# PSUM pool use by the norm reductions interleaved with the output projection and the FFN up-projection

A Trainium2 kernel in Tile, reviewed for correctness before it was run.

## The reference

~~~python
import math
import jax, jax.numpy as jnp
from jax import lax
import numpy as np
D_MODEL = 2048
BATCH = 1
SEQ = 512
DEPTH = 1
CHUNK = 64
Q_BLOCK = 128
HEAD_DIM = 64
D_MIX = D_MODEL
N_GROUPS = 4
GROUP_W = D_MIX // N_GROUPS
SB_HEADS = GROUP_W // HEAD_DIM
SB_WINDOW = 1024
DIFF_HEADS = GROUP_W // (2 * HEAD_DIM)
DIFF_WINDOW = 1024
LRU_BLOCKS = 8
LRU_BW = GROUP_W // LRU_BLOCKS
LRU_C = 8.0
LRU_CONV = 4
SC_CONV = 3
D_FF = 2 * D_MODEL
FFN_CONV = 3
N_BUCKETS = 32
MAX_DISTANCE = 128
N_IN_BLOCKS = 11
IN_COLS = N_IN_BLOCKS * GROUP_W
NORM_EPS = 1e-6
NEG_INF = -1e30
kernel_name = "hybrid_parallel_group_stream_encoder"
def rms_norm(x, g):
    xf = x.astype(jnp.float32)
    y = xf * lax.rsqrt(jnp.mean(xf * xf, axis=-1, keepdims=True) + NORM_EPS)
    return (y * g.astype(jnp.float32)).astype(x.dtype)
def causal_dwconv(x, w):
    K = w.shape[0]
    S = x.shape[1]
    xp = jnp.pad(x, ((0, 0), (K - 1, 0), (0, 0)))
    y = xp[:, 0:S] * w[0]
    for k in range(1, K):
        y = y + xp[:, k:k + S] * w[k]
    return y
def t5_bucket(rel):
    nb = N_BUCKETS // 2
    max_exact = nb // 2
    ret = jnp.where(rel > 0, nb, 0)
    n = jnp.abs(rel)
    large = max_exact + (jnp.log(jnp.maximum(n, 1).astype(jnp.float32) / max_exact)
                         / math.log(MAX_DISTANCE / max_exact) * (nb - max_exact)).astype(jnp.int32)
    large = jnp.minimum(large, nb - 1)
    return ret + jnp.where(n < max_exact, n, large)
def stick_breaking_attention(q, k, v):
    Bsz, H, S, d = q.shape
    nb = S // Q_BLOCK
    span = SB_WINDOW + Q_BLOCK
    nkb = span // Q_BLOCK
    scale = d ** -0.5
    kp = jnp.pad(k, ((0, 0), (0, 0), (SB_WINDOW, 0), (0, 0)))
    vp = jnp.pad(v, ((0, 0), (0, 0), (SB_WINDOW, 0), (0, 0)))
    rel = (jnp.arange(span) - SB_WINDOW)[None, :] - jnp.arange(Q_BLOCK)[:, None]
    band = (rel < 0) & (rel >= -SB_WINDOW)
    tri = (jnp.arange(Q_BLOCK)[:, None] > jnp.arange(Q_BLOCK)[None, :]).astype(jnp.float32)
    qb = q.reshape(Bsz, H, nb, Q_BLOCK, d).transpose(2, 0, 1, 3, 4)
    def block(args):
        qi, i = args
        ki = lax.dynamic_slice_in_dim(kp, i * Q_BLOCK, span, axis=2)
        vi = lax.dynamic_slice_in_dim(vp, i * Q_BLOCK, span, axis=2)
        kpos = i * Q_BLOCK - SB_WINDOW + jnp.arange(span)
        allowed = band & (kpos >= 0)[None, :]
        z = jnp.einsum('bhqd,bhkd->bhqk', qi, ki).astype(jnp.float32) * scale
        log_keep = jnp.where(allowed, jax.nn.log_sigmoid(-z), 0.0)
        lk = log_keep.reshape(Bsz, H, Q_BLOCK, nkb, Q_BLOCK)
        within = jnp.einsum('bhqnj,js->bhqns', lk, tri)
        tot = jnp.sum(lk, axis=-1)
        later_blocks = lax.cumsum(tot, axis=3, reverse=True) - tot
        after = (within + later_blocks[..., None]).reshape(Bsz, H, Q_BLOCK, span)
        w = jnp.where(allowed, jnp.exp(jax.nn.log_sigmoid(z) + after), 0.0)
        return jnp.einsum('bhqk,bhkd->bhqd', w.astype(vi.dtype), vi)
    out = lax.map(block, (qb, jnp.arange(nb)))
    return out.transpose(1, 2, 0, 3, 4).reshape(Bsz, H, S, d)
def differential_attention(q, k, v, rel_bias, lam, subln_g, lam_init):
    Bsz, H, _, S, d = q.shape
    nb = S // Q_BLOCK
    span = DIFF_WINDOW + Q_BLOCK
    scale = d ** -0.5
    kp = jnp.pad(k, ((0, 0), (0, 0), (0, 0), (DIFF_WINDOW, 0), (0, 0)))
    vp = jnp.pad(v, ((0, 0), (0, 0), (DIFF_WINDOW, 0), (0, 0)))
    a_key = jnp.arange(span) - DIFF_WINDOW
    a_qry = jnp.arange(Q_BLOCK)
    rel = a_key[None, :] - a_qry[:, None]
    bias = rel_bias.astype(jnp.float32)[t5_bucket(rel)]
    bias = bias.transpose(2, 0, 1)[None, :, None]
    kc = (a_key // CHUNK)[None, :]
    qc = (a_qry // CHUNK)[:, None]
    band = (kc <= qc) & (kc >= qc - DIFF_WINDOW // CHUNK)
    qb = q.reshape(Bsz, H, 2, nb, Q_BLOCK, d).transpose(3, 0, 1, 2, 4, 5)
    def block(args):
        qi, i = args
        ki = lax.dynamic_slice_in_dim(kp, i * Q_BLOCK, span, axis=3)
        vi = lax.dynamic_slice_in_dim(vp, i * Q_BLOCK, span, axis=2)
        kpos = i * Q_BLOCK - DIFF_WINDOW + jnp.arange(span)
        allowed = band & (kpos >= 0)[None, :]
        logits = jnp.einsum('bhmqd,bhmkd->bhmqk', qi, ki).astype(jnp.float32) * scale
        p = jax.nn.softmax(jnp.where(allowed, logits + bias, NEG_INF), axis=-1)
        attn = p[:, :, 0] - lam * p[:, :, 1]
        return jnp.einsum('bhqk,bhke->bhqe', attn.astype(vi.dtype), vi)
    out = lax.map(block, (qb, jnp.arange(nb)))
    out = out.transpose(1, 2, 0, 3, 4).reshape(Bsz, H, S, 2 * d)
    return rms_norm(out, subln_g) * (1.0 - lam_init)
def rg_lru_branch(xb, gate, conv_w, conv_b, w_gate, b_gate, lam):
    Bsz, S, W = xb.shape
    xc = (causal_dwconv(xb, conv_w) + conv_b).astype(jnp.float32)
    xblk = xc.reshape(Bsz, S, LRU_BLOCKS, LRU_BW)
    g = jnp.einsum('bsnc,gncd->gbsnd', xblk, w_gate.astype(jnp.float32)).reshape(2, Bsz, S, W)
    g = jax.nn.sigmoid(g + b_gate.astype(jnp.float32)[:, None, None, :])
    r, i = g[0], g[1]
    log_a = -LRU_C * r * jax.nn.softplus(-lam.astype(jnp.float32))
    a = jnp.exp(log_a)
    b = jnp.sqrt(-jnp.expm1(2.0 * log_a)) * (i * xc)
    def combine(left, right):
        a1, b1 = left
        a2, b2 = right
        return a1 * a2, a2 * b1 + b2
    _, h = lax.associative_scan(combine, (a, b), axis=1)
    return (h * jax.nn.gelu(gate.astype(jnp.float32), approximate=True)).astype(xb.dtype)
def conv_geglu_ffn(h, w_up, conv_w, w_down):
    u = causal_dwconv(h @ w_up, conv_w)
    g, up = jnp.split(u, 2, axis=-1)
    return (jax.nn.gelu(g, approximate=True) * up) @ w_down
def setup_inputs(seed: int = 0) -> dict:
    key = jax.random.key(seed)
    ks = jax.random.split(key, 17)
    f32 = jnp.float32
    nrm = lambda k, s: jax.random.normal(k, s, dtype=f32)
    u = jax.random.uniform(ks[11], (DEPTH, GROUP_W), dtype=f32, minval=0.9, maxval=0.999)
    a0 = u ** (1.0 / LRU_C)
    return {
        "x": nrm(ks[0], (BATCH, SEQ, D_MODEL)),
        "norm_gains": 1.0 + 0.01 * nrm(ks[1], (DEPTH, 4, D_MODEL)),
        "w_in": nrm(ks[2], (DEPTH, D_MODEL, IN_COLS)) * D_MODEL ** -0.5,
        "w_out": nrm(ks[3], (DEPTH, D_MIX, D_MODEL)) * D_MIX ** -0.5,
        "rel_bias": 0.5 * nrm(ks[4], (N_BUCKETS, DIFF_HEADS)),
        "diff_lambda": 0.1 * nrm(ks[5], (DEPTH, 4, HEAD_DIM)),
        "diff_subln_g": 1.0 + 0.01 * nrm(ks[6], (DEPTH, 2 * HEAD_DIM)),
        "lru_conv_w": nrm(ks[7], (DEPTH, LRU_CONV, GROUP_W)) * LRU_CONV ** -0.5,
        "lru_conv_b": 0.01 * nrm(ks[8], (DEPTH, GROUP_W)),
        "lru_w_gate": nrm(ks[9], (DEPTH, 2, LRU_BLOCKS, LRU_BW, LRU_BW)) * LRU_BW ** -0.5,
        "lru_b_gate": 0.01 * nrm(ks[10], (DEPTH, 2, GROUP_W)),
        "lru_lambda": jnp.log(a0) - jnp.log1p(-a0),
        "sc_conv_w": nrm(ks[12], (DEPTH, SC_CONV, GROUP_W)) * SC_CONV ** -0.5,
        "ffn_w_up": nrm(ks[13], (DEPTH, D_MODEL, 2 * D_FF)) * D_MODEL ** -0.5,
        "ffn_conv_w": nrm(ks[14], (DEPTH, FFN_CONV, 2 * D_FF)) * FFN_CONV ** -0.5,
        "ffn_w_down": nrm(ks[15], (DEPTH, D_FF, D_MODEL)) * D_FF ** -0.5,
    }
def reference(x, norm_gains, w_in, w_out, rel_bias, diff_lambda, diff_subln_g,
              lru_conv_w, lru_conv_b, lru_w_gate, lru_b_gate, lru_lambda,
              sc_conv_w, ffn_w_up, ffn_conv_w, ffn_w_down):
    Bsz, S, _ = x.shape
    for l in range(DEPTH):
        lam_init = 0.8 - 0.6 * math.exp(-0.3 * l)
        h = rms_norm(x, norm_gains[l, 0])
        (sb_q, sb_k, sb_v, df_q, df_k, df_v,
         lru_x, lru_g, sc_b, sc_c, sc_x) = jnp.split(h @ w_in[l], N_IN_BLOCKS, axis=-1)
        to_heads = lambda t: t.reshape(Bsz, S, SB_HEADS, HEAD_DIM).transpose(0, 2, 1, 3)
        y_sb = stick_breaking_attention(to_heads(sb_q), to_heads(sb_k), to_heads(sb_v))
        y_sb = y_sb.transpose(0, 2, 1, 3).reshape(Bsz, S, GROUP_W)
        to_pairs = lambda t: t.reshape(Bsz, S, DIFF_HEADS, 2, HEAD_DIM).transpose(0, 2, 3, 1, 4)
        lv = diff_lambda[l].astype(jnp.float32)
        lam = jnp.exp(jnp.sum(lv[0] * lv[1])) - jnp.exp(jnp.sum(lv[2] * lv[3])) + lam_init
        dv = df_v.reshape(Bsz, S, DIFF_HEADS, 2 * HEAD_DIM).transpose(0, 2, 1, 3)
        y_df = differential_attention(to_pairs(df_q), to_pairs(df_k), dv, rel_bias, lam,
                                      diff_subln_g[l], lam_init)
        y_df = y_df.transpose(0, 2, 1, 3).reshape(Bsz, S, GROUP_W)
        y_lru = rg_lru_branch(lru_x, lru_g, lru_conv_w[l], lru_conv_b[l],
                              lru_w_gate[l], lru_b_gate[l], lru_lambda[l])
        y_sc = sc_b * causal_dwconv(sc_c * sc_x, sc_conv_w[l])
        mixed = jnp.concatenate([y_sb, y_df.astype(x.dtype), y_lru, y_sc], axis=-1) @ w_out[l]
        x = x + rms_norm(mixed, norm_gains[l, 1])
        h = rms_norm(x, norm_gains[l, 2])
        x = x + rms_norm(conv_geglu_ffn(h, ffn_w_up[l], ffn_conv_w[l], ffn_w_down[l]),
                         norm_gains[l, 3])
    return x
_drawn_inputs = setup_inputs
def setup_inputs(seed=0):
    import zlib
    import numpy as np
    out = dict(_drawn_inputs(seed))
    spreads = {}
    factors = {'norm_gains': 3.023,
     'diff_subln_g': 64.0,
     'lru_conv_b': 15.893,
     'lru_b_gate': 64.0,
     'diff_lambda': 2.903}
    for name, (base, spread) in spreads.items():
        noise = np.random.default_rng([zlib.crc32(name.encode()), seed]).standard_normal(out[name].shape)
        drawn = base * np.exp(spread * noise) if base else spread * noise
        out[name] = __import__('jax').numpy.asarray(drawn.astype(out[name].dtype))
    for name, factor in factors.items():
        out[name] = (out[name] * factor).astype(out[name].dtype)
    return out
~~~

## The kernel before

This version deadlocked:

~~~text
DeadlockException: Deadlock detected!
Tile ub_7630 (needed by I-7631, InstMemset from kernel.py::727) is waiting for a slot of tag 'ub' (without tag= or offset=, a tile's tag is its name) of pool 'ubp' (bufs=8); all of that tag's slots are held by ub_6733, ub_6742, ub_6751, ub_6760, ub_7060, ub_7069, ub_7078, ub_7087.
Tile w_hi_6347 (needed by I-6350, InstTensorCopy from kernel.py::76) is waiting for a slot of tag 'w_hi' (without tag= or offset=, a tile's tag is its name) of pool 'wp' (bufs=3); all of that tag's slots are held by w_hi_6214, w_hi_6287, w_hi_6317.
Tile pa_6237 (needed by I-6238, InstMatmult from kernel.py::676) is waiting for a slot of tag 'pa' (without tag= or offset=, a tile's tag is its name) of pool 'pa' (bufs=4); all of that tag's slots are held by pa_6149, pa_6150, pa_6151, pa_6152.
Tile w_raw_6457 (needed by I-6460, InstDMACopy from kernel.py::75) is waiting for a slot of tag 'w_raw' (without tag= or offset=, a tile's tag is its name) of pool 'wp' (bufs=3); all of that tag's slots are held by w_raw_6346, w_raw_6376, w_raw_6406.
If the tiles on a line above must be live at the same time, raise bufs= for their tag or give some of them another tag.
  line 982, in kernel: with tile.TileContext(nc) as tc:
~~~

Parts that the change does not touch are left out, as marked.

~~~python
from contextlib import ExitStack
import numpy as np
import concourse.bass as bass
import concourse.tile as tile
from concourse import mybir
from concourse._compat import with_exitstack
F32 = mybir.dt.float32
F32R = mybir.dt.float32r
AF = mybir.ActivationFunctionType
ALU = mybir.AluOpType
PSUM = bass.MemoryType.PSUM
DRAM = bass.MemoryType.DRAM
P = 128
S = 512
D = 2048
KT = D // P
FF = 2 * D
EPS = 1e-6
AHEAD = 1000000
NORM2_AT = 40
ALL = slice(0, S)
HALVES = (slice(0, S // 2), slice(S // 2, S))
NEG = -1e30
LAM_INIT = 0.8 - 0.6
PC = {}
# ... lines 26 to 30 left out
NPAR = _n
CI, CT, C1, CH = 0, 128, 256, 384
NCON = CH + 640
KB = {0: (0, 512), 1: (512, 384), 3: (896, 128), 2: (1024, 256)}
BANKS = ((0, 512, (0,)), (512, 512, (1, 3)), (1024, 256, (2,)))
@with_exitstack
def trunk(ctx: ExitStack, tc: tile.TileContext, xT, params, consts, wgate, w_in, w_out, w_up0, w_up, w_dn, out):
    nc = tc.nc
    V, A, G, T = nc.vector, nc.scalar, nc.gpsimd, nc.tensor
    ctx.enter_context(tc.manual_schedule(engines={mybir.EngineType.PE}))
    const = ctx.enter_context(tc.tile_pool(name="const", bufs=1))
    act = ctx.enter_context(tc.tile_pool(name="act", bufs=1))
    wp = ctx.enter_context(tc.tile_pool(name="wp", bufs=3))
    dram = ctx.enter_context(tc.tile_pool(name="dram", bufs=1, space=DRAM))
    mm = ctx.enter_context(tc.tile_pool(name="mm", bufs=4, space=PSUM))
    pa = ctx.enter_context(tc.tile_pool(name="pa", bufs=4, space=PSUM))
    def mm_tile():
        return mm.tile([P, S], F32, name="mm")
    def pa_tile():
        return pa.tile([P, S], F32, name="pa")
    par = const.tile([P, NPAR], F32, name="par")
    with tc.high_priority(offset=AHEAD):
        nc.sync.dma_start(out=par[:, 0:64], in_=params[:, 0:64])
    con = const.tile([P, CH], F32, name="con")
    eps = const.tile([P, 1], F32, name="eps")
# ... lines 56 to 64 left out
    def chunk(src, pieces=1, place=None):
        with tc.high_priority(offset=AHEAD):
            raw = wp.tile([P, 2, S], F32, name="w_raw")
            if place is None:
                hi = wp.tile([P, 2, S], F32R, name="w_hi")
                lo = wp.tile([P, 2, S], F32R, name="w_lo")
# ... lines 71 to 90 left out
    def matmul3(ps, sh, sl, mh, ml, first, last):
        T.matmul(ps, lhsT=sh, rhs=mh, start=first, stop=False)
        T.matmul(ps, lhsT=sh, rhs=ml, start=False, stop=False)
        T.matmul(ps, lhsT=sl, rhs=mh, start=False, stop=last)
    def group(chunks, hi, lo, order, evac, pool_tile=mm_tile, ts=ALL, before=None, tokens_out=False):
        n = len(chunks)
        w = ts.stop - ts.start
# ... lines 98 to 145 left out
    def order_act(ins):
        for i in held_back:
            if i.name != ins.ins.name:
                tc.add_manual_dep(ins.ins, i.name, mybir.DependencyInfo(
                    mybir.DependencyClass.NoSync, mybir.DependencyReason.DATA), reason="table sets")
        return ins
    def quads(name, dt):
        return [act.tile([P, 4, S], dt, name=f"{name}{q}") for q in range(4)]
# ... lines 154 to 156 left out
    y_d = [dram.tile([P, S], F32, name=f"y_d{k}") for k in range(KT)]
    x1_d = [dram.tile([P, 4, S], F32, name=f"x1_d{q}") for q in range(4)]
    g_d = [dram.tile([P, S], F32, name=f"g_d{k}") for k in range(FF // P)]
    f_d = dram.tile([4, 640], F32, name="f_d")
    rows_d = [dram.tile([P, 640], F32, name=f"rows_d{h}") for h in range(4)]
    with ExitStack() as ph:
        big = ph.enter_context(tc.tile_pool(name="big", bufs=19))
        t2p = ph.enter_context(tc.tile_pool(name="t2p", bufs=8))
        t5p = ph.enter_context(tc.tile_pool(name="t5p", bufs=6))
        ph1 = ph.enter_context(tc.tile_pool(name="ph1", bufs=1))
        sm = ph.enter_context(tc.tile_pool(name="sm", bufs=4))
        def t2(dt=F32):
            return t2p.tile([P, S], dt, name="t2")
        def t515():
            return t2p.tile([P, 515], F32, name="t515", bufs=2)
        def t5(dt=F32):
            return t5p.tile([P, 1280], dt, name="t5")
        def big_tile(dt=F32):
            return big.tile([P, S], dt, name="big")
        def value_tile():
            return ph1.tile([P, S], F32, name="vd", bufs=4)
# ... lines 178 to 196 left out
        tri_r = const.tile([P, P], F32R, name="tri_r")
        ones_r = const.tile([P, P], F32R, name="ones_r")
        rstd0 = ph1.tile([P, S], F32, name="rstd0")
        rcol = ph1.tile([P, 4], F32, name="rcol")
# ... lines 201 to 207 left out
        def norm0():
            ps = pa_tile()
            T.matmul(ps, lhsT=ones, rhs=ssum, start=True, stop=True)
            with tc.high_priority(offset=AHEAD):
                rstd_of(ps, D, rstd0, t2)
        def norm0_columns():
            ps = pa_tile()
            for tb in range(4):
                T.matmul(ps[:, tb:tb + 1], lhsT=rstd0[:, tb * P:(tb + 1) * P], rhs=ident[:, 0:1],
# ... lines 217 to 249 left out
        negb = ph1.tile([P, 8], F32, name="negb")
# ... lines 251 to 253 left out
        sp8 = ph1.tile([P, 4], F32, name="sp8")
        nsp8 = ph1.tile([P, 4], F32, name="nsp8")
        la_e = ph1.tile([P, 4], F32, name="la_e")
        la_s = ph1.tile([P, 4], F32, name="la_s")
        la_q = ph1.tile([P, 4], F32, name="la_q")
        la_m = ph1.tile([P, 4], F32, name="la_m")
# ... lines 260 to 274 left out
        lm = ph1.tile([P, 2], F32, name="lm")
        lmp = ph1.tile([P, 128], F32, name="lmp")
# ... lines 277 to 282 left out
        lam = ph1.tile([P, 1], F32, name="lam")
        V.scalar_tensor_tensor(out=lam, in0=lm[:, 0:1], scalar=LAM_INIT, in1=lm[:, 1:2],
                               op0=ALU.add, op1=ALU.subtract)
        gsub = ph1.tile([P, 1], F32, name="gsub")
        V.tensor_scalar(out=gsub, in0=pc("sub_g"), scalar1=1.0 - LAM_INIT, scalar2=0.0,
                        op0=ALU.mult, op1=ALU.add)
        def lru(pair, xs, gs):
# ... lines 290 to 306 left out
            def gates(b):
                xc = keep[b]
                sig = []
                for gi in range(2):
                    ps = pa_tile()
                    T.matmul(ps, lhsT=wg[gi][:, b, :], rhs=xc, start=True, stop=True)
                    e = big_tile()
# ... lines 314 to 344 left out
        TT = {}
        def bias_values():
# ... lines 347 to 349 left out
            for c0, cw in ((0, 512), (512, 128)):
                ps = pa_tile()
                T.matmul(ps[0:4, 0:cw], lhsT=par[0:32, PC["rel"]:PC["rel"] + 4], rhs=onehot[:, c0:c0 + cw],
                         start=True, stop=True)
# ... lines 354 to 357 left out
        def bias_load(h):
            TT[h] = (ph1.tile([P, S], F32, name="TT0") if h == 0 else
# ... lines 360 to 364 left out
        LOW, HIGH = slice(0, 64), slice(64, 128)
# ... lines 366 to 397 left out
        def pair_tile():
            return ph1.tile([P, 8, 2, 64], F32R, name="vs", bufs=4)
        def v_group(g, evac):
            in_group(g, evac, tokens_out=True)
        def stick(t0, pr, e, qk, vs):
# ... lines 403 to 409 left out
            def logits(bank):
# ... lines 411 to 413 left out
                sp, ls, sh, sl = (st[n] for n in ("sp", "ls", "sh", "sl"))
                z = pa_tile()
                for kb in kbs:
                    off, w = KB[kb]
# ... lines 418 to 432 left out
            def sums(bank):
                c0, cw, kbs = BANKS[bank]
                cum = pa_tile()
                todo = []
                for part in (st["sh"], st["sl"]):
# ... lines 438 to 456 left out
            def values():
                o = pa_tile()
                for kb, low in ((0, 0), (0, 1), (1, 1), (2, 1), (3, 1), (1, 0), (2, 0), (3, 0)):
                    cs = slice(KB[kb][0], KB[kb][0] + KB[kb][1])
# ... lines 461 to 473 left out
            for n, bank in enumerate((1, 2, 0)):
                at(t0 + n, lambda bank=bank: logits(bank))
            for n, bank in enumerate((2, 1, 0)):
                at(t0 + 7 + n, lambda bank=bank: sums(bank))
            at(t0 + 9, weights)
            at(t0 + 16, values)
        pre = []
        def preload():
            pre.append(order_act(A.preload_act_table_set("natural_log_exp_and_others")))
        at(clock[0] + 26, preload)
        ys, vs = {}, []
        def stick_values(u, ps):
            t = pair_tile()
            split(ps.rearrange("p (h d) -> p h d", d=64), t[:, :, 0], t[:, :, 1], rcol[:, u:u + 1])
            vs.append(t)
        v_group(2, stick_values)
        t0 = 0
        for g, prs in ((3, (0, 1)), (4, (2, 3))):
            qk = (Scores(), Scores())
            qk_group(g, qk)
            t0 = max(t0, clock[0] + 2)
            for i, pr in enumerate(prs):
                for e in range(2):
                    stick(t0, pr, e, qk[i], vs)
                    t0 += 12
        def diff(t0, h, qk, vd):
            st = {}
            def probs(i):
                w = P * (i + 1)
                p, rs = [], []
                for m in range(2):
                    lg = pa_tile()
                    qk.straight(lg[:, 0:w], m, slice(i * P, (i + 1) * P), slice(0, w))
                    pt = t2()
                    mx = sm.tile([P, 4], F32, name="mx")
                    V.tensor_tensor_reduce(out=pt[:, 0:w], in0=lg[:, 0:w], in1=TT[h][:, 512 - w:512], scale=1.0,
                                           scalar=-3.0e38, op0=ALU.add, op1=ALU.max, accum_out=mx[:, 0:1])
                    V.tensor_scalar(out=mx[:, 1:2], in0=mx[:, 0:1], scalar1=-1.0, scalar2=0.0,
                                    op0=ALU.mult, op1=ALU.add)
                    with tc.issue_after(pre[0].ins):
                        A.activation(out=pt[:, 0:w], in_=pt[:, 0:w], func=AF.Exp, bias=mx[:, 1:2],
                                     accum_out=mx[:, 2:3])
                    V.reciprocal(out=mx[:, 3:4], in_=mx[:, 2:3])
                    p.append(pt)
                    rs.append(mx)
                V.tensor_tensor(out=rs[1][:, 3:4], in0=rs[1][:, 3:4], in1=lam, op=ALU.mult)
                V.tensor_scalar(out=p[1][:, 0:w], in0=p[1][:, 0:w], scalar1=rs[1][:, 3:4], scalar2=0.0,
                                op0=ALU.mult, op1=ALU.add)
                V.scalar_tensor_tensor(out=p[0][:, 0:w], in0=p[0][:, 0:w], scalar=rs[0][:, 3:4], in1=p[1][:, 0:w],
                                       op0=ALU.mult, op1=ALU.subtract)
                st["p", i] = p[0]
            def flips(i):
                w = P * (i + 1)
                ps = pa_tile()
                for kb in range(i + 1):
                    T.transpose(out=ps[:, kb * P:(kb + 1) * P], in_=st["p", i][:, kb * P:(kb + 1) * P], identity=ident)
                st["at", i] = t2()
                A.copy(out=st["at", i][:, 0:w], in_=ps[:, 0:w])
            def values(i):
                if i == 0:
                    st["o"] = pa_tile()
                for kb in range(i + 1):
                    T.matmul(st["o"][:, i * P:(i + 1) * P], lhsT=vd[kb][:, h * P:(h + 1) * P],
                             rhs=st["at", i][:, kb * P:(kb + 1) * P], start=kb == 0, stop=kb == i)
                if i == 3:
                    st["ot"], st["sq"] = t2(), t2()
                    A.copy(out=st["ot"], in_=st["o"])
                    A.activation(out=st["sq"], in_=st["o"], func=AF.Square)
            def norm():
                ps = pa_tile()
                T.matmul(ps, lhsT=ones, rhs=st["sq"], start=True, stop=True)
                with tc.issue_after(pre[0].ins):
                    rstd_of(ps, P, st["sq"], t2)
                V.scalar_tensor_tensor(out=st["ot"], in0=st["ot"], scalar=gsub, in1=st["sq"],
                                       op0=ALU.mult, op1=ALU.mult)
                store_y(4 + h, st["ot"])
            for i in range(4):
                at(t0 + 7 * i, lambda i=i: probs(i))
                at(t0 + 7 * i + 8, lambda i=i: flips(i))
                at(t0 + 7 * i + 12, lambda i=i: values(i))
            at(t0 + 36, norm)
        for h in range(4):
            at(clock[0] + 4 + 2 * h, lambda h=h: bias_rows(h))
        at(clock[0] + 20, lambda: bias_load(0))
        for h in range(1, 4):
            at(t0 + 4 + 2 * h, lambda h=h: bias_load(h))
        vd = []
        def diff_values(u, ps):
            t = value_tile()
            A.activation(out=t, in_=ps, func=AF.Copy, scale=rcol[:, u:u + 1])
            vd.append(t)
        v_group(5, diff_values)
        for g, hs in ((6, (0, 1)), (7, (2, 3))):
            qk = (Scores(), Scores())
            qk_group(g, qk)
            t0 = max(t0, clock[0] + 2)
            for i, h in enumerate(hs):
                diff(t0, h, qk[i], vd)
                t0 += 28
        sc, y_sc = {}, {}
        def sc_done(b):
            cb, xb, bb = sc[("c", b)], sc[("x", b)], sc[("b", b)]
            V.tensor_tensor(out=cb[:, 3:515], in0=cb[:, 3:515], in1=xb, op=ALU.mult)
            t = t2()
            V.tensor_scalar(out=t, in0=cb[:, 1:513], scalar1=pc("sc_w", 3 * b), scalar2=0.0,
                            op0=ALU.mult, op1=ALU.add)
            for j in (1, 2):
                V.scalar_tensor_tensor(out=t, in0=cb[:, 1 + j:513 + j], scalar=pc("sc_w", 3 * b + j), in1=t,
                                       op0=ALU.mult, op1=ALU.add)
            V.tensor_tensor(out=bb, in0=t, in1=bb, op=ALU.mult)
            y_sc[12 + b] = bb
        for gi, units in enumerate(SC_ORDER):
            def evac(u, ps, units=units):
                kind, b = units[u]
                if kind == "c":
                    t = t515()
                    V.memset(t[:, 0:3], 0.0)
                    mul_rstd(t[:, 3:515], ps)
                else:
                    t = big_tile()
                    mul_rstd(t, ps)
                sc[(kind, b)] = t
            in_group(8 + gi, evac, Y_ORDER if gi == 2 else natural)
            done = [b for b in range(4) if all((kd, b) in sc for kd in "cxb")]
            for b in done:
                sc_done(b)
                for kd in "cxb":
                    sc.pop((kd, b))
        assert not beside
        with tc.high_priority(offset=AHEAD):
            for k in Y_ORDER:
                if k in y_sc:
                    yr = y_sc[k]
                elif k % 2 == 0:
                    pair = t5()
                    for kk in range(2):
                        nc.sync.dma_start(out=pair[:, kk * S:(kk + 1) * S], in_=y_d[k + kk])
                    yr = pair[:, 0:S]
                else:
                    yr = pair[:, S:2 * S]
                split(yr, act_h[k], act_l[k])
    with ExitStack() as ph:
        big = ph.enter_context(tc.tile_pool(name="bigf", bufs=4))
        ffp = ph.enter_context(tc.tile_pool(name="ffp", bufs=2))
        up_ph = ph.enter_context(ExitStack())
        ph2 = up_ph.enter_context(tc.tile_pool(name="ph2", bufs=1))
        t2p = up_ph.enter_context(tc.tile_pool(name="t2f", bufs=8))
        ubp = up_ph.enter_context(tc.tile_pool(name="ubp", bufs=8))
        def t2(dt=F32):
            return t2p.tile([P, S], dt, name="f2")
        def t1(dt=F32):
            return t2p.tile([P, S // 2], dt, name="f1", bufs=3)
        class SumSq:
            def __init__(self, tag="q2", bufs=4, direct=1):
                self.n, self.tag, self.bufs, self.direct, self.last = 0, tag, bufs, direct, []
                self.acc = ph2.tile([P, S // 2], F32, name="ss", bufs=2)
            def add(self, src):
                sq = t2p.tile([P, S // 2], F32, name=self.tag, bufs=self.bufs)
                A.activation(out=sq, in_=src, func=AF.Square)
                if self.n == 0:
                    self.first = sq
                elif self.n < KT - self.direct:
                    G.tensor_tensor(out=self.acc, in0=self.first if self.n == 1 else self.acc, in1=sq, op=ALU.add)
                else:
                    self.last.append(sq)
                self.n += 1
                return self.n == KT
            def rstd(self, dst):
                ps = pa_tile()[:, 0:S // 2]
                terms = [self.acc] + self.last
                for n, t in enumerate(terms):
                    T.matmul(ps, lhsT=ones, rhs=t, start=n == 0, stop=n == len(terms) - 1)
                with tc.high_priority(offset=AHEAD):
                    return rstd_of(ps, D, dst, t1)
        rstd1 = ph2.tile([P, S], F32, name="rstd1")
        rstd2 = ph2.tile([P, S], F32, name="rstd2")
        ss1 = [SumSq("q1", 4), SumSq("q1", 4)]
        mg = {}
        xs = [ffp.tile([P, 4, S], F32, name="gh" if q % 2 == 0 else "gl") for q in range(4)]
        for q in range(4):
            nc.sync.dma_start(out=xs[q], in_=xT[4 * q:4 * q + 4].rearrange("k p t -> p k t"))
        def residual(hf):
            ts = HALVES[hf]
            ss1[hf].rstd(rstd1[:, ts])
            acc = ph2.tile([P, 2, S // 2], F32, name="s2")
            for k in range(0, KT, 2):
                ks = slice(k % 4, k % 4 + 2)
                x1 = xs[k // 4][:, ks, ts]
                m = mg[k // 4][:, ks, ts]
                V.tensor_tensor(out=m, in0=m, in1=repeated(rstd1[:, ts], 2), op=ALU.mult)
                V.tensor_tensor(out=x1, in0=x1, in1=m, op=ALU.add)
                sq = acc if k == 0 else t2p.tile([P, 2, S // 2], F32, name="q2", bufs=2)
                A.activation(out=sq, in_=x1, func=AF.Square)
                if k > 0:
                    V.tensor_tensor(out=acc, in0=acc, in1=sq, op=ALU.add)
                if k % 4 == 2:
                    nc.sync.dma_start(out=x1_d[k // 4][:, :, ts], in_=xs[k // 4][:, :, ts])
            at(clock[0] + NORM2_AT, lambda: norm2(hf, acc))
        def norm2(hf, acc):
            ts = HALVES[hf]
            ps = pa_tile()[:, 0:S // 2]
            for i in range(2):
                T.matmul(ps, lhsT=ones, rhs=acc[:, i], start=i == 0, stop=i == 1)
            with tc.high_priority(offset=AHEAD):
                rstd_of(ps, D, rstd2[:, ts], t1)
            for k in range(0, KT, 2):
                ks = slice(k % 4, k % 4 + 2)
                for i in range(2):
                    h = xs[k // 4][:, k % 4 + i, ts]
                    V.scalar_tensor_tensor(out=h, in0=h, scalar=gain(2, k + i), in1=rstd2[:, ts],
                                           op0=ALU.mult, op1=ALU.mult)
                split(xs[k // 4][:, ks, ts], quads_h[k // 4][:, ks, ts], quads_l[k // 4][:, ks, ts])
            if hf == 1:
                sums_of_h()
        H0, H1 = HALVES
        half_k = [range(0, KT // 2), range(KT // 2, KT)]
        tops = {n: ([act_h[k][:, ts] for k in half_k[kh]], [act_l[k][:, ts] for k in half_k[kh]])
                for n, kh, ts in (("11", 0, H0), ("21", 1, H0), ("22", 1, H1))}
        def sums_of_h():
            t13 = [big.tile([P, KT // 2, S // 2], F32R, name="big") for _ in range(4)]
            xr = [x.bitcast(F32R) for x in xs]
            for i in range(2):
                h11, h12, h21, h22 = xs[i][:, :, H0], xs[i][:, :, H1], xs[2 + i][:, :, H0], xs[2 + i][:, :, H1]
                ks = slice(4 * i, 4 * i + 4)
                V.tensor_tensor(out=h11, in0=h11, in1=h12, op=ALU.subtract)
                split(h11, t13[0][:, ks], t13[1][:, ks])
                V.tensor_tensor(out=h12, in0=h22, in1=h12, op=ALU.subtract)
                split(h12, t13[2][:, ks], t13[3][:, ks])
                V.scalar_tensor_tensor(out=h22, in0=h11, scalar=-1.0, in1=h22, op0=ALU.mult, op1=ALU.subtract)
                V.scalar_tensor_tensor(out=h21, in0=h22, scalar=-1.0, in1=h21, op0=ALU.mult, op1=ALU.subtract)
                split(h22, xr[i][:, :, H0], xr[2 + i][:, :, H1])
                split(h21, xr[i][:, :, H1], xr[2 + i][:, :, H0])
            for n, hi, lo in (("T1", t13[0], t13[1]), ("T3", t13[2], t13[3])):
                tops[n] = ([hi[:, k] for k in range(8)], [lo[:, k] for k in range(8)])
            for n, ha, la in (("T2", H0, H1), ("T4", H1, H0)):
                tops[n] = ([xr[k // 4][:, k % 4, ha] for k in range(8)], [xr[2 + k // 4][:, k % 4, la] for k in range(8)])
        def out_group(g, hfs, ts, pool_tile):
            def evac(u, ps):
                k = 4 * g + u
                if g not in mg:
                    mg[g] = big.tile([P, 4, S], F32, name="big")
                A.activation(out=mg[g][:, u, ts], in_=ps, func=AF.Copy, scale=gain(1, k))
                for hf in hfs:
                    if ss1[hf].add(ps if len(hfs) == 1 else ps[:, HALVES[hf]]):
                        at(clock[0] + 4, lambda: residual(hf))
            group([w_out[g, c] for c in range(8)], act_h, act_l, Y_ORDER, evac, pool_tile, ts)
        for g in range(2):
            out_group(g, (0, 1), ALL, mm_tile)
        for hf in range(2):
            for g in range(2, 4):
                out_group(g, (hf,), HALVES[hf], mm_tile if g == 2 else pa_tile)
        def up_tile():
            t = ubp.tile([P, 514], F32, name="ub")
            V.memset(t[:, 0:2], 0.0)
            return t
        neg_w = ph2.tile([P, 96], F32, name="neg_w")
        fw = PC["ffn_w"]
        V.tensor_scalar(out=neg_w, in0=par[:, fw + 96:fw + 192], scalar1=-1.0, scalar2=0.0,
                        op0=ALU.mult, op1=ALU.add)
        def conv(t, half, unit, minus=False):
            def tap(i):
                n = 3 * unit + i
                return neg_w[:, n:n + 1] if minus else pc("ffn_w", 96 * half + n)
            y = t2()
            A.activation(out=y, in_=t[:, 0:512], func=AF.Copy, scale=tap(0))
            for i in (1, 2):
                V.scalar_tensor_tensor(out=y, in0=t[:, i:i + 512], scalar=tap(i), in1=y, op0=ALU.mult, op1=ALU.add)
            if half == 0:
                mark = traced()
                A.activation(out=y, in_=y, func=AF.Gelu_apprx_tanh)
                after_act(mark)
            return y
        def glu(unit, gate, value):
            V.tensor_tensor(out=value, in0=value, in1=gate, op=ALU.mult)
            nc.sync.dma_start(out=g_d[unit], in_=value)
        ub, gates = {}, {}
        def up_plain(half, ts):
            def evac(u, ps):
                if ts.start == 0:
                    ub[half, u] = up_tile()
                t = ub[half, u]
                V.tensor_copy(out=t[:, 2 + ts.start:2 + ts.stop], in_=ps)
                return (lambda: done(u)) if ts.stop == S else None
            def done(u):
                y = conv(ub[half, u], half, u)
                if half == 0:
                    gates[u] = y
                else:
                    glu(u, gates[u], y)
            group([w_up0[half, c] for c in range(8)], act_h, act_l, natural, evac,
                  mm_tile if half == 0 else pa_tile, ts)
        for ts in HALVES:
            for half in range(2):
                up_plain(half, ts)
        spare = [q[:, :, H1].bitcast(F32) for qs in (quads_h, quads_l) for q in qs[0:2]]
        turn = [0]
        def flat(t):
            return t.rearrange("p a b -> p (a b)")
        def by4(t):
            return flat(t).rearrange("p (a b) -> p a b", a=4)
        def up_unit(unit):
            src = w_up[unit - 4]
            def raw(a, b):
                with tc.high_priority(offset=AHEAD):
                    t = wp.tile([P, 2, S], F32, name="w_raw")
                    nc.sync.dma_start(out=t, in_=src[a, b])
                return by4(t)
            def operand(v):
                with tc.high_priority(offset=AHEAD):
                    hi, lo = wp.tile([P, 2, S], F32R, name="w_hi"), wp.tile([P, 2, S], F32R, name="w_lo")
                    w_split.append(A.copy(out=by4(hi), in_=v))
                    V.tensor_tensor(out=by4(lo), in0=v, in1=by4(hi).bitcast(F32), op=ALU.subtract)
                return flat(hi), flat(lo)
            def add(out, a, b):
                with tc.high_priority(offset=AHEAD):
                    V.tensor_tensor(out=out, in0=a, in1=b, op=ALU.add)
            def product(ps, ops, name, first, last):
                hi, lo = ops
                th, tl = tops[name]
                for k in range(8):
                    ks = slice(k * P, (k + 1) * P)
                    matmul3(ps, hi[:, ks], lo[:, ks], th[k], tl[k], first and k == 0, last and k == 7)
                    if k % 2 == 1:
                        tick()
            ug, uv = up_tile(), up_tile()
            lo_, hi_ = slice(2, 258), slice(258, 514)
            s3, a22 = spare[turn[0] % 2], spare[2 + turn[0] % 2]
            turn[0] += 1
            x, y, w = (mm_tile()[:, 0:256] for _ in range(3))
            a11, a21 = raw(0, 0), raw(1, 0)
            add(s3, a11, a21)
            with tc.high_priority(offset=AHEAD):
                G.dma_start(out=a21, in_=src[1, 1].rearrange("p a b -> p (a b)").rearrange("p (a b) -> p a b", a=4),
                            accum_op=ALU.add)
            s1 = a21
            a12 = raw(0, 1)
            o11 = operand(a11)
            add(a11, a11, s1)
            s2 = a11
            o12 = operand(a12)
            product(x, o11, "11", True, True)
            with tc.high_priority(offset=AHEAD):
                A.copy(out=ug[:, lo_], in_=x)
            o2 = operand(s2)
            add(a12, a12, s2)
            s4 = a12
            product(w, o12, "21", True, True)
            with tc.high_priority(offset=AHEAD):
                V.tensor_tensor(out=ug[:, lo_], in0=ug[:, lo_], in1=w, op=ALU.add)
            o1 = operand(s1)
            product(x, o2, "T2", False, True)
            with tc.high_priority(offset=AHEAD):
                A.copy(out=ug[:, hi_], in_=x)
                nc.sync.dma_start(out=a22, in_=src[1, 1].rearrange("p a b -> p (a b)").rearrange("p (a b) -> p a b", a=4))
            o4 = operand(s4)
            product(y, o1, "T1", True, True)
            with tc.high_priority(offset=AHEAD):
                A.copy(out=uv[:, hi_], in_=y)
            o3 = operand(s3)
            product(y, o4, "22", False, True)
            with tc.high_priority(offset=AHEAD):
                V.tensor_tensor(out=ug[:, hi_], in0=ug[:, hi_], in1=y, op=ALU.add)
            gate = conv(ug, 0, unit)
            o22 = operand(a22)
            product(x, o3, "T3", False, True)
            with tc.high_priority(offset=AHEAD):
                V.tensor_tensor(out=uv[:, hi_], in0=uv[:, hi_], in1=x, op=ALU.add)
            product(x, o22, "T4", False, True)
            with tc.high_priority(offset=AHEAD):
                A.copy(out=uv[:, lo_], in_=x)
            glu(unit, gate, conv(uv, 1, unit, minus=True))
        for unit in range(4, FF // P):
            up_unit(unit)
        up_ph.close()
        ph2 = ph.enter_context(tc.tile_pool(name="ph3", bufs=1))
        t2p = ph.enter_context(tc.tile_pool(name="t3f", bufs=5))
        rstd3 = ph2.tile([P, S], F32, name="rstd3")
        g_h, g_l = [], []
        def place(n):
            if n in (0, 3):
                return big.tile([P, 4, S], F32R, name="big")
            if n in (4, 5):
                return ffp.tile([P, 4, S], F32R, name="gh" if len(g_h) == len(g_l) else "gl")
            i = {1: 2, 2: 3, 6: 0, 7: 1}[n]
            return act.tile([P, 4, S], F32R, name=f"a{'h' if len(g_h) == len(g_l) else 'l'}{i}")
        def load_g(n):
            hi = place(n)
            g_h.extend(hi[:, i] for i in range(4))
            lo = place(n)
            g_l.extend(lo[:, i] for i in range(4))
            for i in range(4):
                y = t2()
                with tc.high_priority(offset=AHEAD):
                    nc.sync.dma_start(out=y, in_=g_d[4 * n + i])
                    split(y, hi[:, i], lo[:, i])
        for n in range(8):
            load_g(n)
        order_act(A.preload_act_table_set("natural_log_exp_and_others"))
        m3 = [ph2.tile([P, 4, S], F32, name=f"m3{q}") for q in range(4)]
        ss3 = [SumSq("q3", 2), SumSq("q3", 2, 4)]
        def down_group(g, hfs, ts, pool_tile):
# ... lines 875 to 892 left out
        for g in range(3):
            down_group(g, (0, 1), ALL, mm_tile if g % 2 == 0 else pa_tile)
        for hf in range(2):
            down_group(3, (hf,), HALVES[hf], pa_tile if hf == 0 else mm_tile)
        flush()
Y_ORDER = [8, 9, 10, 11, 0, 1, 2, 3, 4, 5, 6, 7, 12, 13, 14, 15]
SC_ORDER = (
# ... lines 900 to 926 left out
def _layout(x, norm_gains, w_in, w_out, rel_bias, diff_lambda, diff_subln_g, lru_conv_w, lru_conv_b,
# ... lines 928 to 948 left out
    B = {n: 4 * i for i, n in enumerate(("sq", "sk", "sv", "dq", "dk", "dv", "lx", "lg", "b", "c", "x"))}
# ... lines 950 to 971 left out
def kernel(**inputs):
# ... lines 973 to 977 left out
    for name, a in named.items():
        arrays[f"in_{name}_dram"] = a
        args.append(nc.dram_tensor(f"in_{name}_dram", a.shape, mybir.dt.from_np(a.dtype), kind="ExternalInput").ap())
    args.append(nc.dram_tensor("out_0_dram", (2, KT // 2, P, 2, S // 2), F32, kind="ExternalOutput").ap())
# ... lines 982 to 987 left out
~~~

## The change

The second RMS norm of each token half runs beside the dense matmul groups, `NORM2_AT` ticks after the residual of that half, so that its vector work hides behind PE work. At that point the running group accumulates in the four `pa` banks. The change therefore takes the norm's small column-sum accumulator from the `mm` pool, whose banks the previous group has already evacuated. Nothing else about the norm changes.

~~~diff
--- before.py
+++ after.py
@@ -670,9 +670,9 @@
                     nc.sync.dma_start(out=x1_d[k // 4][:, :, ts], in_=xs[k // 4][:, :, ts])
             at(clock[0] + NORM2_AT, lambda: norm2(hf, acc))
         def norm2(hf, acc):
             ts = HALVES[hf]
-            ps = pa_tile()[:, 0:S // 2]
+            ps = mm_tile()[:, 0:S // 2]
             for i in range(2):
                 T.matmul(ps, lhsT=ones, rhs=acc[:, i], start=i == 0, stop=i == 1)
             with tc.high_priority(offset=AHEAD):
                 rstd_of(ps, D, rstd2[:, ts], t1)
~~~

## The check

The check is the build for the chip, then a run in the instruction-level simulator with its race detector on. The run must end, and the outputs must be finite and agree with the reference within bounds. The ways it can end:

A. it passes
B. a data race: two accesses to the same memory (SBUF, PSUM or DRAM) that nothing orders, a PSUM bank conflict among them
C. a semaphore race: a wait that different increments can meet, or an increment or clear that is not ordered with a wait and can change what the wait sees
D. deadlock or hang: instructions wait on each other for ever, whether the build finds the cycle, the simulator stops, or the run times out
E. NaN or inf turns up in an output or on the way
F. wrong values: finite, but they differ from the reference by more than the check allows
G. a read of memory that was never written or still holds another tile's data, or an access out of bounds
H. the build refuses the kernel: no space, an operand or instruction that the hardware rules do not allow, or a check of the builder such as low-precision accumulation
I. the chip stops the program with an error

## The review, before the run

**What stalled before.** The root line is `pa_6237`, needed by the matmul at line 676, which is `norm2`. The holders `pa_6149`..`pa_6152` were allocated together, so they are the four accumulators of one `pa` group. PE is under `manual_schedule`, so the group's remaining matmuls sit behind the `norm2` matmul and its tiles can never be released. The waits on `w_hi`, `w_raw` and `ub` follow from the stalled PE.

**Which group is running at each `norm2`.** `w_raw` ids step by 30: six for a chunk and 24 matmuls. That is four units of six matmuls, and `product` also ticks once per six matmuls. A group of eight chunks is then 32 ticks.

- From the start of the phase: out groups 0 and 1 cover 0–64 (`mm`). Half 0 has group 2 at 64–96 (`mm`) and group 3 at 96–128 (`pa`). Half 1 has group 2 at 128–160 (`mm`) and group 3 at 160–192 (`pa`).
- `up_plain` follows: H0 gate 192–224 (`mm`), H0 value 224–256 (`pa`), H1 gate 256–288 (`mm`), H1 value 288–320 (`pa`).
- `residual(0)` falls near 132 and `norm2(0)` near 172, inside a `pa` group. The ids agree: chunks at 6153, 6183 and 6213, then 18 matmuls, then 6237.
- `residual(1)` falls near 196 and `norm2(1)` near 236, again inside a `pa` group. Between `ub_6760` and `ub_7060` the ids leave 71 beyond the chunks and matmuls, which fits `norm2` plus `sums_of_h`.

**Slots after the change.**
- `norm2(0)`: the last `mm` user is group 2 of half 1. Its evacuation reads (`A.activation` into `mg`, and the square) need nothing that comes later on PE. One `mm` slot is taken, read by `rstd_of`, and released before the H0 gate group wants four. That group needs `norm2(0)`'s output anyway.
- `norm2(1)`: the H0 gate group's `mm` tiles are drained by `V.tensor_copy` into `ub`. Eight `ub` slots cover the eight plain-unit tiles, so the drain cannot block. The slot is free again before the H1 gate group.
- `residual` still uses `pa` through `SumSq.rstd`. Both calls land in `mm` groups (132 and 196), after the preceding `pa` group has drained.
- First-write order in `mm` is group, norm, group, as in the PE program.

**Other buffers.**
- `s2` has one slot. `residual(1)` writes it after `norm2(0)`'s matmuls, which are earlier on PE. Safe.
- `q1` has four slots for two interleaved sums. At most the two `first` tiles and two fresh ones are live. Safe.
- `big`: `t13` takes four slots from `mg`, whose last reads are in `residual(1)`. Safe.
- `norm2(0)` writes only H0 of the quads while the running group reads H1. `norm2(1)` finishes in program order before the H1 up groups. Safe.
- `w_hi`/`w_lo` in `up_unit`: operands are made in the order they are consumed (o11, o12, o2, o1, o4, o3, o22). Three slots suffice.

**PSUM semantics.** Both pools hand out `[P, S]` F32, one full bank as the Trainium skill's PSUM page gives it. The norm's `start=i == 0` therefore clears the bits of its own bank only. The columns read are the 256 written.

**Numerics.** The values are unchanged; only the bank differs. The Winograd signs were worked through: `s1` and `s2` pair with negated T1 and T2, and the value half comes out negated and is undone by `neg_w`. All four output blocks are consistent.

**Least trusted place.** `ss3` shares tag `q3` with `bufs=2`. If the omitted `down_group` interleaves both halves unit by unit, the two `first` tiles would fill the tag and the next square could not be written. The change does not touch that code, and the earlier stall lies before it on PE, so the old message neither confirms nor excludes it. The omitted evacuation probably orders the halves so that two suffice.

Chances: A 0.80, B 0.02, C 0.01, D 0.10, E 0.01, F 0.03, G 0.01, H 0.02, I 0.00.
Forecast: A

## The result

The version deadlocked.

~~~text
DeadlockException: Deadlock detected!
Tile f2_16384 (needed by I-16385, InstDMACopy from kernel.py::888) is waiting for a slot of tag 'f2' (without tag= or offset=, a tile's tag is its name) of pool 't3f' (bufs=5); all of that tag's slots are held by f2_16359, f2_16364, f2_16369, f2_16374, f2_16379.
Tile q3_14765 (needed by I-14766, InstActivation from kernel.py::632) is waiting for a slot of tag 'q3' (without tag= or offset=, a tile's tag is its name) of pool 't3f' (bufs=2); all of that tag's slots are held by q3_14754, q3_14756.
Tile mm_15310 (needed by I-15325, InstMatmult from kernel.py::92) is waiting for a slot of tag 'mm' (without tag= or offset=, a tile's tag is its name) of pool 'mm' (bufs=4); all of that tag's slots are held by mm_14288, mm_14289, mm_14290, mm_15309.
Tile w_hi_15404 (needed by I-15407, InstTensorCopy from kernel.py::76) is waiting for a slot of tag 'w_hi' (without tag= or offset=, a tile's tag is its name) of pool 'wp' (bufs=3); all of that tag's slots are held by w_hi_15314, w_hi_15344, w_hi_15374.
Tile w_raw_15493 (needed by I-15496, InstDMACopy from kernel.py::75) is waiting for a slot of tag 'w_raw' (without tag= or offset=, a tile's tag is its name) of pool 'wp' (bufs=3); all of that tag's slots are held by w_raw_15403, w_raw_15433, w_raw_15463.
If the tiles on a line above must be live at the same time, raise bufs= for their tag or give some of them another tag.
  line 982, in kernel: with tile.TileContext(nc) as tc:
~~~

## The repair

A later version passed the same check. Against the failing version:

~~~diff
--- before.py
+++ after.py
@@ -82,22 +82,23 @@
         assert block >= clock[0], (block, clock[0])
         beside.setdefault(block, []).append(fn)
     def tick():
         clock[0] += 1
         for fn in beside.pop(clock[0], ()):
             fn()
     def flush():
         while beside:
             tick()
-    def matmul3(ps, sh, sl, mh, ml, first, last):
-        T.matmul(ps, lhsT=sh, rhs=mh, start=first, stop=False)
-        T.matmul(ps, lhsT=sh, rhs=ml, start=False, stop=False)
-        T.matmul(ps, lhsT=sl, rhs=mh, start=False, stop=last)
+    def matmul3(ps, sh, sl, mh, ml, first, last, more=False):
+        kw = {"skip_group_check": True} if more else {}
+        T.matmul(ps, lhsT=sh, rhs=mh, start=first, stop=False, **kw)
+        T.matmul(ps, lhsT=sh, rhs=ml, start=False, stop=False, **kw)
+        T.matmul(ps, lhsT=sl, rhs=mh, start=False, stop=last, **kw)
     def group(chunks, hi, lo, order, evac, pool_tile=mm_tile, ts=ALL, before=None, tokens_out=False):
         n = len(chunks)
         w = ts.stop - ts.start
         pss = [pool_tile()[:, 0:w] for _ in range(4)]
         for c in range(n):
             if before is not None:
                 before(c)
             fine = before is not None and c == 0
             wh, wl = chunks[c]() if callable(chunks[c]) else chunk(chunks[c], 2 if fine else 1)
@@ -685,34 +686,44 @@
                 split(xs[k // 4][:, ks, ts], quads_h[k // 4][:, ks, ts], quads_l[k // 4][:, ks, ts])
             if hf == 1:
                 sums_of_h()
         H0, H1 = HALVES
         half_k = [range(0, KT // 2), range(KT // 2, KT)]
         tops = {n: ([act_h[k][:, ts] for k in half_k[kh]], [act_l[k][:, ts] for k in half_k[kh]])
                 for n, kh, ts in (("11", 0, H0), ("21", 1, H0), ("22", 1, H1))}
         def sums_of_h():
             t13 = [big.tile([P, KT // 2, S // 2], F32R, name="big") for _ in range(4)]
-            xr = [x.bitcast(F32R) for x in xs]
             for i in range(2):
-                h11, h12, h21, h22 = xs[i][:, :, H0], xs[i][:, :, H1], xs[2 + i][:, :, H0], xs[2 + i][:, :, H1]
+                h11, h12, h22 = xs[i][:, :, H0], xs[i][:, :, H1], xs[2 + i][:, :, H1]
                 ks = slice(4 * i, 4 * i + 4)
                 V.tensor_tensor(out=h11, in0=h11, in1=h12, op=ALU.subtract)
                 split(h11, t13[0][:, ks], t13[1][:, ks])
                 V.tensor_tensor(out=h12, in0=h22, in1=h12, op=ALU.subtract)
                 split(h12, t13[2][:, ks], t13[3][:, ks])
-                V.scalar_tensor_tensor(out=h22, in0=h11, scalar=-1.0, in1=h22, op0=ALU.mult, op1=ALU.subtract)
+            for i in range(2):
+                t1, h21, h22 = xs[i][:, :, H0], xs[2 + i][:, :, H0], xs[2 + i][:, :, H1]
+                V.scalar_tensor_tensor(out=h22, in0=t1, scalar=-1.0, in1=h22, op0=ALU.mult, op1=ALU.subtract)
                 V.scalar_tensor_tensor(out=h21, in0=h22, scalar=-1.0, in1=h21, op0=ALU.mult, op1=ALU.subtract)
-                split(h22, xr[i][:, :, H0], xr[2 + i][:, :, H1])
-                split(h21, xr[i][:, :, H1], xr[2 + i][:, :, H0])
             for n, hi, lo in (("T1", t13[0], t13[1]), ("T3", t13[2], t13[3])):
                 tops[n] = ([hi[:, k] for k in range(8)], [lo[:, k] for k in range(8)])
-            for n, ha, la in (("T2", H0, H1), ("T4", H1, H0)):
-                tops[n] = ([xr[k // 4][:, k % 4, ha] for k in range(8)], [xr[2 + k // 4][:, k % 4, la] for k in range(8)])
+            for n, name, ts, qs in (("T2", "gh", H1, quads_h), ("T4", "gl", H0, quads_l)):
+                hi = ffp.tile([P, KT // 2, S // 2], F32R, name=name)
+                for i in range(2):
+                    A.copy(out=hi[:, 4 * i:4 * i + 4], in_=xs[2 + i][:, :, ts])
+                tops[n] = ([hi[:, k] for k in range(8)], [qs[k // 4][:, k % 4, H1] for k in range(8)])
+                late.append((hi, ts, qs))
+        late = []
+        def low_parts():
+            with tc.high_priority(offset=AHEAD):
+                for hi, ts, qs in late:
+                    for i in range(2):
+                        V.tensor_tensor(out=qs[i][:, :, H1], in0=xs[2 + i][:, :, ts],
+                                        in1=hi[:, 4 * i:4 * i + 4].bitcast(F32), op=ALU.subtract)
         def out_group(g, hfs, ts, pool_tile):
             def evac(u, ps):
                 k = 4 * g + u
                 if g not in mg:
                     mg[g] = big.tile([P, 4, S], F32, name="big")
                 A.activation(out=mg[g][:, u, ts], in_=ps, func=AF.Copy, scale=gain(1, k))
                 for hf in hfs:
                     if ss1[hf].add(ps if len(hfs) == 1 else ps[:, HALVES[hf]]):
                         at(clock[0] + 4, lambda: residual(hf))
@@ -759,19 +770,21 @@
                 if half == 0:
                     gates[u] = y
                 else:
                     glu(u, gates[u], y)
             group([w_up0[half, c] for c in range(8)], act_h, act_l, natural, evac,
                   mm_tile if half == 0 else pa_tile, ts)
         for ts in HALVES:
             for half in range(2):
                 up_plain(half, ts)
-        spare = [q[:, :, H1].bitcast(F32) for qs in (quads_h, quads_l) for q in qs[0:2]]
+        low_parts()
+        spare = [t[:, 2 * i:2 * i + 2].rearrange("p a b -> p (a b)").rearrange("p (a b) -> p a b", a=4)
+                 for t in [ffp.tile([P, 4, S], F32, name=name) for name in ("gh", "gl")] for i in range(2)]
         turn = [0]
         def flat(t):
             return t.rearrange("p a b -> p (a b)")
         def by4(t):
             return flat(t).rearrange("p (a b) -> p a b", a=4)
         def up_unit(unit):
             src = w_up[unit - 4]
             def raw(a, b):
                 with tc.high_priority(offset=AHEAD):
@@ -781,70 +794,70 @@
             def operand(v):
                 with tc.high_priority(offset=AHEAD):
                     hi, lo = wp.tile([P, 2, S], F32R, name="w_hi"), wp.tile([P, 2, S], F32R, name="w_lo")
                     w_split.append(A.copy(out=by4(hi), in_=v))
                     V.tensor_tensor(out=by4(lo), in0=v, in1=by4(hi).bitcast(F32), op=ALU.subtract)
                 return flat(hi), flat(lo)
             def add(out, a, b):
                 with tc.high_priority(offset=AHEAD):
                     V.tensor_tensor(out=out, in0=a, in1=b, op=ALU.add)
-            def product(ps, ops, name, first, last):
+            def product(ps, ops, name, first):
                 hi, lo = ops
                 th, tl = tops[name]
                 for k in range(8):
                     ks = slice(k * P, (k + 1) * P)
-                    matmul3(ps, hi[:, ks], lo[:, ks], th[k], tl[k], first and k == 0, last and k == 7)
+                    matmul3(ps, hi[:, ks], lo[:, ks], th[k], tl[k], first and k == 0, k == 7, not first)
                     if k % 2 == 1:
                         tick()
             ug, uv = up_tile(), up_tile()
             lo_, hi_ = slice(2, 258), slice(258, 514)
             s3, a22 = spare[turn[0] % 2], spare[2 + turn[0] % 2]
             turn[0] += 1
             x, y, w = (mm_tile()[:, 0:256] for _ in range(3))
             a11, a21 = raw(0, 0), raw(1, 0)
             add(s3, a11, a21)
             with tc.high_priority(offset=AHEAD):
                 G.dma_start(out=a21, in_=src[1, 1].rearrange("p a b -> p (a b)").rearrange("p (a b) -> p a b", a=4),
                             accum_op=ALU.add)
             s1 = a21
             a12 = raw(0, 1)
             o11 = operand(a11)
             add(a11, a11, s1)
             s2 = a11
             o12 = operand(a12)
-            product(x, o11, "11", True, True)
+            product(x, o11, "11", True)
             with tc.high_priority(offset=AHEAD):
                 A.copy(out=ug[:, lo_], in_=x)
             o2 = operand(s2)
             add(a12, a12, s2)
             s4 = a12
-            product(w, o12, "21", True, True)
+            product(w, o12, "21", True)
             with tc.high_priority(offset=AHEAD):
                 V.tensor_tensor(out=ug[:, lo_], in0=ug[:, lo_], in1=w, op=ALU.add)
             o1 = operand(s1)
-            product(x, o2, "T2", False, True)
+            product(x, o2, "T2", False)
             with tc.high_priority(offset=AHEAD):
                 A.copy(out=ug[:, hi_], in_=x)
                 nc.sync.dma_start(out=a22, in_=src[1, 1].rearrange("p a b -> p (a b)").rearrange("p (a b) -> p a b", a=4))
             o4 = operand(s4)
-            product(y, o1, "T1", True, True)
+            product(y, o1, "T1", True)
             with tc.high_priority(offset=AHEAD):
                 A.copy(out=uv[:, hi_], in_=y)
             o3 = operand(s3)
-            product(y, o4, "22", False, True)
+            product(y, o4, "22", False)
             with tc.high_priority(offset=AHEAD):
                 V.tensor_tensor(out=ug[:, hi_], in0=ug[:, hi_], in1=y, op=ALU.add)
             gate = conv(ug, 0, unit)
             o22 = operand(a22)
-            product(x, o3, "T3", False, True)
+            product(x, o3, "T3", False)
             with tc.high_priority(offset=AHEAD):
                 V.tensor_tensor(out=uv[:, hi_], in0=uv[:, hi_], in1=x, op=ALU.add)
-            product(x, o22, "T4", False, True)
+            product(x, o22, "T4", False)
             with tc.high_priority(offset=AHEAD):
                 A.copy(out=uv[:, lo_], in_=x)
             glu(unit, gate, conv(uv, 1, unit, minus=True))
         for unit in range(4, FF // P):
             up_unit(unit)
         up_ph.close()
         ph2 = ph.enter_context(tc.tile_pool(name="ph3", bufs=1))
         t2p = ph.enter_context(tc.tile_pool(name="t3f", bufs=5))
         rstd3 = ph2.tile([P, S], F32, name="rstd3")
@@ -864,19 +877,19 @@
             for i in range(4):
                 y = t2()
                 with tc.high_priority(offset=AHEAD):
                     nc.sync.dma_start(out=y, in_=g_d[4 * n + i])
                     split(y, hi[:, i], lo[:, i])
         for n in range(8):
             load_g(n)
         order_act(A.preload_act_table_set("natural_log_exp_and_others"))
         m3 = [ph2.tile([P, 4, S], F32, name=f"m3{q}") for q in range(4)]
-        ss3 = [SumSq("q3", 2), SumSq("q3", 2, 4)]
+        ss3 = [SumSq("q3", 4), SumSq("q3", 4, 2)]
         def down_group(g, hfs, ts, pool_tile):
             def evac(u, ps):
                 A.activation(out=m3[g][:, u, ts], in_=ps, func=AF.Copy, scale=gain(3, 4 * g + u))
                 for hf in hfs:
                     if ss3[hf].add(ps if len(hfs) == 1 else ps[:, HALVES[hf]]):
                         at(clock[0] + 4, lambda hf=hf: finish(hf))
             group([w_dn[c // 2, g, c % 2] for c in range(16)], g_h, g_l, range(32), evac, pool_tile, ts)
         def finish(hf):
             ts = HALVES[hf]
~~~

## Which parts matter

Each of these was run through the same check:

- only the part of the repair at lines 702 to 768 (from `V.scalar_tensor_tensor(out=h22, in0=h11, scalar=-1.0, in1=h22, op0=ALU`) of the failing version: deadlocked, as before

## Why

**The lines.** The root is `ss3 = [SumSq("q3", 2), SumSq("q3", 2, 4)]`. Both halves' sums share tag `q3` with two slots. `SumSq.add` keeps its first square in `self.first` until the second call, where one `G.tensor_tensor` reads the first and second squares together. `down_group(g, (0, 1), ALL, ...)` runs both sums. Its evacuation, visible in the repair's context, calls `ss3[hf].add(...)` for each half inside each unit.

**Counting out group 0.**
- A chunk takes 30 numbers: three tiles, three instructions, 24 matmuls.
- The held `mm_14288` to `mm_14290` put the group's first accumulator at 14287.
- Fifteen chunks run from 14291 to 14740. The last chunk's preparation is 14741–14746, unit 0's matmuls are 14747–14752, and the `m3` copy is 14753.
- So `q3_14754` is half 0's first square and `q3_14756` is half 1's.
- Unit 1's six matmuls and copy are 14758–14764. `q3_14765` is half 0's second square, and I-14766 is the `A.activation` in `add` that writes it.

**The cycle, in code order.** The holders `q3_14754` and `q3_14756` come first, then the waiter `q3_14765`. The only reader of `q3_14754` is the G add after I-14766, and that add also reads `q3_14765`. Half 1's add comes later still. The waiter needs a slot whose release lies behind the waiter.

**The other lines of the message are victims.**
- `mm_14287` was freed once unit 0 was evacuated, and group 2's first accumulator `mm_15309` took its slot. Two groups fill exactly the 1022 numbers between them.
- `mm_15310`, first written by unit 1's first matmul I-15325, needs a slot of group 0, whose units 1 to 3 are not evacuated.
- PE is under `manual_schedule`, so it stops there. `w_hi` is held by group 2's chunks 0–2 and `w_raw` by its chunks 3–5.
- The `f2` tiles are later in code. Line 888 is left out, so their consumer is inferred to be the final norm.

**A second shortage behind it.** **The last squares.** `SumSq("q3", 2, 4)` sets `direct=4`. For `n` from 12 to 15 it appends four squares to `self.last`, each live until its matmul in `rstd`. With two slots this is tight, but `rstd` reads each of them in a matmul of its own, which frees its slot for a later one, so by itself it closes no cycle. The build stopped before this part; it was not run alone.

**The tested change.** Moving `norm2` to `mm_tile()` removed the earlier stall at `pa_6237`. The earliest waiter is now far later in code, and the passing version keeps that line.

**What cures it.** The line is `ss3 = [SumSq("q3", 4), SumSq("q3", 4, 2)]`. Four slots hold the two first squares and two fresh ones. `direct=2` leaves two squares of half 1 waiting for `rstd`. This is a real cure: the tiles that must live together now fit. By count, three slots with `direct=2` would also do (not run).

**What does not.** The part at lines 702 to 768 (the new T2/T4 operands, `low_parts` and the new `spare`) deadlocked as before when run alone. `more`/`skip_group_check`, the new `product` signature and the removal of `xr` do not touch `q3` either.

**Not settled.** The `ss3` line was not run alone. Whether the remaining edits remove further faults hidden behind this deadlock is not shown.

## On a chip

No chip program came of this version: the exception was raised at `with tile.TileContext(nc) as tc:` while the kernel was being built, so nothing could run. It is not mere caution by the checker, since, with the tiles of a tag first written in code order as Tile does it, three squares must be live in two slots. This rests on the tool message and the code.

## The review in hindsight

The review named the cause: "the two `first` tiles would fill the tag and the next square could not be written". It also saw correctly that the earlier stall could have hidden this, and its account of `norm2` in `mm` held. It still forecast A with D at 0.10.

The step that went wrong is "The omitted evacuation probably orders the halves so that two suffice." That was assumed in the kernel's favour. The evacuation was left out, but the calls `down_group(g, (0, 1), ALL, ...)` were printed, and `out_group`, with the same signature, was printed with its `for hf in hfs:` loop. The sister line `ss1 = [SumSq("q1", 4), SumSq("q1", 4)]` gave that pattern four slots.

A second count did not depend on the order in the omitted lines. The review counted only the `first` tiles. The third argument in `SumSq("q3", 2, 4)` is `direct`, and `self.last.append(sq)` then keeps four squares until `rstd`. Two slots for these four are tight, but `rstd` reads each in a matmul of its own and so frees them one by one; the cycle comes from the two `first` tiles.

## What to carry to other kernels

When a change lifts one deadlock, the code behind it may be tried for the first time, so count the tiles that must live together for each tag up to the end of the kernel. For an accumulator class, count what it keeps between calls (a first term, a list of last terms), sum it over the instances that share the tag and are live together, and add the tile being written. In a deadlock message, begin with the waiter earliest in code whose holders can be released only by an instruction behind it.
